# Regrouping the high-part weight buffers of the column-pair phase: two wide buffers for seven-product quads, two narrow ones for direct quads, with new reuse waits

A Trainium2 kernel in raw Bass, reviewed for correctness before it was run.

## The reference

~~~python
import math
import jax, jax.numpy as jnp
from jax import lax
import numpy as np
D_MODEL = 4096
BATCH = 1
SEQ = 256
DEPTH = 1
MLA_HEADS = 16
Q_LORA_RANK = 1024
KV_LORA_RANK = 512
QK_NOPE_DIM = 128
QK_ROPE_DIM = 64
QK_HEAD_DIM = QK_NOPE_DIM + QK_ROPE_DIM
V_HEAD_DIM = 128
MLA_WIDTH = MLA_HEADS * V_HEAD_DIM
ROPE_THETA = 10000.0
Q_BLOCK = 128
DIL_GROUPS = ((128, 1), (512, 4), (2048, 16))
N_DIL_GROUPS = 3
DSWA_HEADS_PER_GROUP = 8
DSWA_HEADS = N_DIL_GROUPS * DSWA_HEADS_PER_GROUP
DSWA_HEAD_DIM = 128
DSWA_QKV_WIDTH = DSWA_HEADS * DSWA_HEAD_DIM
DSWA_WIDTH = DSWA_HEADS_PER_GROUP * DSWA_HEAD_DIM
REL_BUCKETS = 32
REL_MAX_DISTANCE = 1024
DEEPNORM_ALPHA = (2.0 * DEPTH) ** 0.25
DEEPNORM_BETA = (8.0 * DEPTH) ** -0.25
LN_EPS = 1e-5
RMS_EPS = 1e-6
NEG_INF = -1e30
IN_SPLITS = (
    Q_LORA_RANK,
    KV_LORA_RANK + QK_ROPE_DIM,
    DSWA_QKV_WIDTH,
    DSWA_QKV_WIDTH,
    DSWA_QKV_WIDTH,
    MLA_WIDTH,
    DSWA_WIDTH,
    D_MODEL,
    D_MODEL,
)
IN_WIDTH = sum(IN_SPLITS)
IN_OFFSETS = tuple(int(v) for v in np.cumsum(IN_SPLITS)[:-1])
DSWA_V_START = IN_OFFSETS[3]
DSWA_V_END = IN_OFFSETS[4]
kernel_name = "hybrid_mla_dilated_window_encoder_layer"
def layer_norm(x, g, b):
    xf = x.astype(jnp.float32)
    mu = jnp.mean(xf, axis=-1, keepdims=True)
    xc = xf - mu
    var = jnp.mean(xc * xc, axis=-1, keepdims=True)
    return (xc * lax.rsqrt(var + LN_EPS) * g.astype(jnp.float32) + b.astype(jnp.float32)).astype(x.dtype)
def rms_norm(x, g):
    xf = x.astype(jnp.float32)
    y = xf * lax.rsqrt(jnp.mean(xf * xf, axis=-1, keepdims=True) + RMS_EPS)
    return (y * g.astype(jnp.float32)).astype(x.dtype)
def rope(t, cos, sin):
    half = t.shape[-1] // 2
    t1 = t[..., :half].astype(jnp.float32)
    t2 = t[..., half:].astype(jnp.float32)
    return jnp.concatenate([t1 * cos - t2 * sin, t2 * cos + t1 * sin], axis=-1).astype(t.dtype)
def t5_bucket(rel):
    nb = REL_BUCKETS // 2
    max_exact = nb // 2
    n = jnp.abs(rel)
    nf = jnp.maximum(n, 1).astype(jnp.float32)
    large = max_exact + (jnp.log(nf / max_exact) / math.log(REL_MAX_DISTANCE / max_exact)
                         * (nb - max_exact)).astype(jnp.int32)
    large = jnp.minimum(large, nb - 1)
    return jnp.where(rel > 0, nb, 0) + jnp.where(n < max_exact, n, large)
def mla_attention(q_a, kv_a, q_a_norm_g, w_q_b, kv_a_norm_g, w_kv_b):
    B, S, _ = q_a.shape
    q = (rms_norm(q_a, q_a_norm_g) @ w_q_b).reshape(B, S, MLA_HEADS, QK_HEAD_DIM)
    q_nope, q_pe = q[..., :QK_NOPE_DIM], q[..., QK_NOPE_DIM:]
    c_kv, k_pe = kv_a[..., :KV_LORA_RANK], kv_a[..., KV_LORA_RANK:]
    kv = (rms_norm(c_kv, kv_a_norm_g) @ w_kv_b).reshape(B, S, MLA_HEADS, QK_NOPE_DIM + V_HEAD_DIM)
    k_nope, v = kv[..., :QK_NOPE_DIM], kv[..., QK_NOPE_DIM:]
    pos = jnp.arange(S, dtype=jnp.float32)
    inv_freq = 1.0 / (ROPE_THETA ** (jnp.arange(0, QK_ROPE_DIM, 2, dtype=jnp.float32) / QK_ROPE_DIM))
    ang = pos[:, None] * inv_freq[None, :]
    cos, sin = jnp.cos(ang), jnp.sin(ang)
    q_pe = rope(q_pe, cos[None, :, None, :], sin[None, :, None, :])
    k_pe = rope(k_pe, cos[None], sin[None])
    scale = QK_HEAD_DIM ** -0.5
    n_blk = S // Q_BLOCK
    def to_blocks(t):
        return jnp.moveaxis(t.reshape(B, n_blk, Q_BLOCK, t.shape[2], t.shape[3]), 1, 0)
    def attend(blk):
        qn_b, qp_b = blk
        s = (jnp.einsum('bqhd,bkhd->bhqk', qn_b, k_nope)
             + jnp.einsum('bqhd,bkd->bhqk', qp_b, k_pe)).astype(jnp.float32) * scale
        p = jax.nn.softmax(s, axis=-1)
        return jnp.einsum('bhqk,bkhd->bqhd', p.astype(v.dtype), v)
    o = lax.map(attend, (to_blocks(q_nope), to_blocks(q_pe)))
    return jnp.moveaxis(o, 0, 1).reshape(B, S, MLA_WIDTH)
def dilated_band_attention(q, k, v, bias_tab, window, dil):
    B, S, H, Dh = q.shape
    half = window // (2 * dil)
    L = -(-S // (half * dil)) * half
    nb = L // half
    Sp = L * dil
    pad = ((0, 0), (0, Sp - S), (0, 0), (0, 0))
    def to_res(t):
        return jnp.pad(t, pad).reshape(B, L, dil, H, Dh).transpose(0, 2, 1, 3, 4)
    def band(t):
        widths = [(0, 0), (0, 0), (half, half)] + [(0, 0)] * (t.ndim - 3)
        tb = jnp.pad(t, widths).reshape(t.shape[:2] + (nb + 2, half) + t.shape[3:])
        return jnp.concatenate([tb[:, :, :-2], tb[:, :, 1:-1], tb[:, :, 2:]], axis=3)
    qr = to_res(q).reshape(B, dil, nb, half, H, Dh)
    kb = band(to_res(k))
    vb = band(to_res(v))
    valid = (jnp.arange(Sp) < S).reshape(L, dil).T[None]
    kvalid = band(valid)
    steps = jnp.arange(3 * half)[None, :] - half - jnp.arange(half)[:, None]
    in_band = jnp.abs(steps) <= half
    bias = jnp.transpose(bias_tab[t5_bucket(steps * dil)], (2, 0, 1)).astype(jnp.float32)
    s = jnp.einsum('brnqhd,brnkhd->brnhqk', qr, kb).astype(jnp.float32) * (Dh ** -0.5) + bias
    mask = in_band & kvalid[:, :, :, None, None, :]
    s = jnp.where(mask, s, NEG_INF)
    m = jnp.max(s, axis=-1, keepdims=True)
    p = jnp.exp(s - m)
    den = jnp.sum(p, axis=-1, keepdims=True)
    o = jnp.einsum('brnhqk,brnkhd->brnqhd', (p / den).astype(v.dtype), vb)
    lse = (m + jnp.log(den))[..., 0]
    o = o.reshape(B, dil, L, H, Dh).transpose(0, 2, 1, 3, 4).reshape(B, Sp, H, Dh)[:, :S]
    lse = lse.transpose(0, 1, 2, 4, 3).reshape(B, dil, L, H).transpose(0, 2, 1, 3).reshape(B, Sp, H)[:, :S]
    return o, lse
def dilated_mixture(dq, dk, dv, rel_bias):
    B, S, _ = dq.shape
    q = dq.reshape(B, S, DSWA_HEADS, DSWA_HEAD_DIM)
    k = dk.reshape(B, S, DSWA_HEADS, DSWA_HEAD_DIM)
    v = dv.reshape(B, S, DSWA_HEADS, DSWA_HEAD_DIM)
    outs, lses = [], []
    for g, (window, dil) in enumerate(DIL_GROUPS):
        hs = slice(g * DSWA_HEADS_PER_GROUP, (g + 1) * DSWA_HEADS_PER_GROUP)
        o, lse = dilated_band_attention(q[:, :, hs], k[:, :, hs], v[:, :, hs], rel_bias[:, hs], window, dil)
        outs.append(o)
        lses.append(lse)
    w = jax.nn.softmax(jnp.stack(lses, axis=0), axis=0)
    mix = jnp.sum(w[..., None] * jnp.stack(outs, axis=0).astype(jnp.float32), axis=0)
    return mix.astype(dq.dtype).reshape(B, S, DSWA_WIDTH)
def setup_inputs(seed: int = 0) -> dict:
    key = jax.random.key(seed)
    ks = jax.random.split(key, 16)
    f32 = jnp.float32
    x = jax.random.normal(ks[0], (BATCH, SEQ, D_MODEL), f32)
    emb_ln_g = 1.0 + 0.02 * jax.random.normal(ks[1], (D_MODEL,), f32)
    emb_ln_b = 0.02 * jax.random.normal(ks[2], (D_MODEL,), f32)
    rel_bias = 0.5 * jax.random.normal(ks[3], (REL_BUCKETS, DSWA_HEADS), f32)
    col_scale = jnp.ones((IN_WIDTH,), f32).at[DSWA_V_START:DSWA_V_END].set(DEEPNORM_BETA)
    w_in = jax.random.normal(ks[4], (DEPTH, D_MODEL, IN_WIDTH), f32) * (D_MODEL ** -0.5) * col_scale
    q_a_norm_g = 1.0 + 0.02 * jax.random.normal(ks[5], (DEPTH, Q_LORA_RANK), f32)
    w_q_b = jax.random.normal(ks[6], (DEPTH, Q_LORA_RANK, MLA_HEADS * QK_HEAD_DIM), f32) * (Q_LORA_RANK ** -0.5)
    kv_a_norm_g = 1.0 + 0.02 * jax.random.normal(ks[7], (DEPTH, KV_LORA_RANK), f32)
    kv_col_scale = jnp.tile(jnp.concatenate([jnp.ones((QK_NOPE_DIM,), f32),
                                             jnp.full((V_HEAD_DIM,), DEEPNORM_BETA, f32)]), MLA_HEADS)
    w_kv_b = (jax.random.normal(ks[8], (DEPTH, KV_LORA_RANK, MLA_HEADS * (QK_NOPE_DIM + V_HEAD_DIM)), f32)
              * (KV_LORA_RANK ** -0.5) * kv_col_scale)
    w_o_mla = jax.random.normal(ks[9], (DEPTH, MLA_WIDTH, D_MODEL), f32) * (MLA_WIDTH ** -0.5) * DEEPNORM_BETA
    w_o_dswa = jax.random.normal(ks[10], (DEPTH, DSWA_WIDTH, D_MODEL), f32) * (DSWA_WIDTH ** -0.5) * DEEPNORM_BETA
    w_out = jax.random.normal(ks[11], (DEPTH, D_MODEL, D_MODEL), f32) * (D_MODEL ** -0.5) * DEEPNORM_BETA
    ln_g = 1.0 + 0.02 * jax.random.normal(ks[12], (DEPTH, D_MODEL), f32)
    ln_b = 0.02 * jax.random.normal(ks[13], (DEPTH, D_MODEL), f32)
    return {"x": x, "emb_ln_g": emb_ln_g, "emb_ln_b": emb_ln_b, "rel_bias": rel_bias,
            "w_in": w_in, "q_a_norm_g": q_a_norm_g, "w_q_b": w_q_b, "kv_a_norm_g": kv_a_norm_g,
            "w_kv_b": w_kv_b, "w_o_mla": w_o_mla, "w_o_dswa": w_o_dswa, "w_out": w_out,
            "ln_g": ln_g, "ln_b": ln_b}
def reference(x, emb_ln_g, emb_ln_b, rel_bias, w_in, q_a_norm_g, w_q_b, kv_a_norm_g,
              w_kv_b, w_o_mla, w_o_dswa, w_out, ln_g, ln_b):
    h = layer_norm(x, emb_ln_g, emb_ln_b)
    for l in range(DEPTH):
        proj = h @ w_in[l]
        q_a, kv_a, dq, dk, dv, g_mla, g_dswa, r_mla, r_dswa = jnp.split(proj, IN_OFFSETS, axis=-1)
        a = mla_attention(q_a, kv_a, q_a_norm_g[l], w_q_b[l], kv_a_norm_g[l], w_kv_b[l])
        y_mla = (a * jax.nn.silu(g_mla)) @ w_o_mla[l]
        b = dilated_mixture(dq, dk, dv, rel_bias)
        y_dswa = (b * jax.nn.silu(g_dswa)) @ w_o_dswa[l]
        merged = jax.nn.sigmoid(r_mla) * y_mla + jax.nn.sigmoid(r_dswa) * y_dswa
        out = merged @ w_out[l]
        h = layer_norm(DEEPNORM_ALPHA * h + out, ln_g[l], ln_b[l])
    return h
_drawn_inputs = setup_inputs
def setup_inputs(seed=0):
    import zlib
    import numpy as np
    out = dict(_drawn_inputs(seed))
    spreads = {}
    factors = {'emb_ln_g': 2.775,
     'emb_ln_b': 2.823,
     'rel_bias': 8.0,
     'w_in': 4.713,
     'q_a_norm_g': 8.0,
     'w_q_b': 8.0,
     'kv_a_norm_g': 8.0,
     'w_kv_b': 7.679,
     'w_o_mla': 8.0,
     'w_o_dswa': 7.627,
     'w_out': 5.752,
     'ln_g': 2.875,
     'ln_b': 2.879}
    for name, (base, spread) in spreads.items():
        noise = np.random.default_rng([zlib.crc32(name.encode()), seed]).standard_normal(out[name].shape)
        drawn = base * np.exp(spread * noise) if base else spread * noise
        out[name] = __import__('jax').numpy.asarray(drawn.astype(out[name].dtype))
    for name, factor in factors.items():
        out[name] = (out[name] * factor).astype(out[name].dtype)
    return out
~~~

## The kernel before

This version passed the check below.

Parts that the change does not touch are left out, as marked.

~~~python
import numpy as np
from contextlib import ExitStack, contextmanager
import concourse.bass as bass
from concourse import mybir
F32 = mybir.dt.float32
F32R = mybir.dt.float32r
ALU = mybir.AluOpType
ACT = mybir.ActivationFunctionType
AX = mybir.AxisListType
P = 128
D = 4096
SEQ = 256
TT = SEQ // P
Q_RANK, KV_RANK = 1024, 512
MLA_HEADS, NOPE, ROPE, HD = 16, 128, 64, 128
QHD = NOPE + ROPE
MLA_W = MLA_HEADS * HD
GROUPS = ((128, 1), (512, 4), (2048, 16))
NG, GH = len(GROUPS), 8
DS_W = GH * HD
QKV_W = NG * DS_W
BUCKETS, MAX_DIST = 32, 1024
ALPHA = 2.0 ** 0.25
LN_EPS, RMS_EPS, NEG = 1e-5, 1e-6, -1e30
MLA_SCALE, DS_SCALE = QHD ** -0.5, HD ** -0.5
COL_QA = 0
COL_KVA = COL_QA + Q_RANK
COL_DQ = COL_KVA + KV_RANK + ROPE
COL_DK = COL_DQ + QKV_W
COL_DV = COL_DK + QKV_W
COL_GM = COL_DV + QKV_W
COL_GD = COL_GM + MLA_W
COL_RM = COL_GD + DS_W
COL_RD = COL_RM + D
RES, LEN = TT, P
NDR, NDL = 2 * RES - 1, 2 * LEN - 1
ROWLEN = NDR * NDL
PITCH = 768
CW = 512
RING = 4
XPARTS = D // CW
AHEAD = 3
Z_CUTS = (0, 2, 4, 8, 16, 24, 32)
WARM = 3
KT = D // P
QUAD = CW // HD
UNIT_Q = 2 * QHD
KV_PAIRS, OTHER_PAIRS, GATE_PAIRS = 6, 2, 7
PAIRS = KV_PAIRS + OTHER_PAIRS + GATE_PAIRS
QUADS = KT // 2
BLOCK_COLS = [COL_DK + CW * n for n in range(2 * KV_PAIRS)] + [COL_GM + CW, COL_GM + 2 * CW, COL_GM + 3 * CW, COL_RD + 7 * CW] \
    + [COL_RM + CW + CW * n for n in range(2 * GATE_PAIRS)]
K_BLOCK, V_BLOCK, GM_BLOCK = 0, KV_PAIRS, 2 * KV_PAIRS
RM_BLOCK = GM_BLOCK + 2 * OTHER_PAIRS
RD_BLOCKS = [RM_BLOCK + GATE_PAIRS + n for n in range(GATE_PAIRS)] + [GM_BLOCK + 3]
SEVEN = tuple(range(2, QUADS - 1, 2))
NQ = PAIRS * QUADS
RAWS, HIS = 4, 3
def is_seven(g):
    return g % QUADS in SEVEN
def hi_buffer(g):
    return 0 if g == 0 else (g + 1) % HIS
def sevens_before(g):
    return sum(is_seven(n) for n in range(g))
def splits_before(g):
    return g + sevens_before(g)
def pair_loads(p):
    return [(0, 2, BLOCK_COLS[2 * p])] if BLOCK_COLS[2 * p + 1] == BLOCK_COLS[2 * p] + CW else \
        [(i, 1, BLOCK_COLS[2 * p + i]) for i in range(2)]
def quad_arrivals(g):
    return 16 * sum(len(pair_loads(n // QUADS)) for n in range(g % RAWS, g + 1, RAWS))
def gated_pieces(p):
    if p < KV_PAIRS + OTHER_PAIRS - 1:
        return ()
    return (1, 2) if p == KV_PAIRS + OTHER_PAIRS - 1 else (1, 2, 4)
def gated_before(p):
    return sum(len(gated_pieces(n)) for n in range(p))
def positions():
    t, p = np.meshgrid(np.arange(TT), np.arange(P), indexing="ij")
    return TT * p + t
def rope_table():
    inv = np.float32(1.0) / (np.float32(10000.0) ** (np.arange(0, ROPE, 2, dtype=np.float32) / np.float32(ROPE)))
    ang = (positions().astype(np.float32)[:, :, None] * inv[None, None, :].astype(np.float32)).astype(np.float32)
    cos, sin = np.cos(ang.astype(np.float64)), np.sin(ang.astype(np.float64))
    both = np.stack([np.concatenate([cos, cos], -1), np.concatenate([-sin, sin], -1)], 0)
    return np.ascontiguousarray(both.transpose(2, 0, 1, 3).astype(np.float32))
def bucket_table():
    dr, dl = np.meshgrid(np.arange(NDR) - (RES - 1), np.arange(NDL) - (LEN - 1), indexing="ij")
    rel = (RES * dl + dr).reshape(-1)
    nb = BUCKETS // 2
    exact = nb // 2
    n = np.abs(rel)
    large = exact + (np.log(np.maximum(n, 1) / exact) / np.log(MAX_DIST / exact) * (nb - exact)).astype(np.int64)
    b = np.where(rel > 0, nb, 0) + np.where(n < exact, n, np.minimum(large, nb - 1))
    table = np.zeros((BUCKETS + NG, rel.size), np.float32)
    table[b, np.arange(rel.size)] = 1.0
    for g, (window, dil) in enumerate(GROUPS):
        ok = (n % dil == 0) & (n <= window // 2)
        table[BUCKETS + g] = np.where(ok, 0.0, NEG)
    return np.ascontiguousarray(table[:, ::-1])
class Chunk:
    def __init__(self, w, col, per, left, slots, kt, width, side):
        self.w, self.col, self.per, self.left = w, col, per, left
        self.slots, self.kt, self.width, self.side = slots, kt, width, side
class Section:
    def __init__(self, name, turns, chunks):
        self.name, self.turns, self.chunks = name, turns, chunks
        self.per_slot, self.per_chunk = sum(c.slots for c in chunks), len(chunks)
def sections():
    def full(col, per, side, w="in"):
# ... lines 111 to 148 left out
    for s in out:
        s.slot0, s.chunk0 = slot, chunk
        slot += s.per_slot * (s.turns or 1)
        chunk += s.per_chunk * (s.turns or 1)
        assert s.slot0 % RING == 0 and s.per_slot % RING == 0
        assert s.turns is None or s.per_chunk % 2 == 0
    return out, slot, chunk
SECTIONS, NSLOTS, NCHUNKS = sections()
SEC = {s.name: s for s in SECTIONS}
def at(i, per, base):
    return base if i is None else i * per + base
@contextmanager
def turns(nc, engine, section):
    if section.turns is None:
        yield None
    else:
        with nc.Fori(0, section.turns, engines=(engine.engine,), hint_back_edge=True) as i:
            yield i
def slots_of(section):
    n = 0
    for ci, c in enumerate(section.chunks):
        for j in range(c.slots):
            yield c, ci, j, n
            n += 1
class Steps:
# ... lines 174 to 177 left out
    def leave(self, turns_):
        if self.i is not None:
            assert self.n - self.base == self.per, (self.sem, self.n - self.base)
            self.n = self.base + self.per * turns_
# ... lines 182 to 187 left out
VECTOR_STEPS = {"mla": 3, "dswa": 36, "out": 8}
POOL_STEPS = {"mla": 2}
T_STEPS = (("qa0", 6), ("qa0", 10), ("qa0", 14), ("kva0", 4), ("kva0", 8), ("kva0", 12), ("kva1", 12))
LAST_BLOCKS = D // CW
LAST_STORES = tuple((t, first, n) for t in range(TT) for first, n in ((0, 1), (1, 2), (3, 2), (5, 2), (7, 1)))
ROWS_LO = 32
ROWS = ROWS_LO + 3
def z_piece_of(k):
    return [n for n, end in enumerate(Z_CUTS[1:]) if k < end][0]
def bias_dmas(head):
    return TT if head < QUAD else 1
def bias_arrivals(head):
    return 16 * sum(bias_dmas(n) for n in range(head + 1) if n % 2 == head % 2)
def program(nc, x, emb_g, emb_b, rel_bias, w_in, qa_g, w_qb, kva_g, w_kvb, w_om, w_od, w_out, ln_g, ln_b, out):
    ident_c = nc.inline_tensor(np.eye(P, dtype=np.float32), name="identity_const").ap()
    rope_c = nc.inline_tensor(rope_table(), name="rope_const").ap()
    bucket_c = nc.inline_tensor(bucket_table(), name="bucket_const").ap()
    group_c = nc.inline_tensor(np.repeat(np.eye(NG, dtype=np.float32), GH, axis=1), name="group_const").ap()
    blocks_d = nc.dram_tensor("pair_blocks", (2 * PAIRS, P, TT, CW), F32).ap()
    bias_rows_d = nc.dram_tensor("bias_rows", (NG * GH, PITCH), F32).ap()
    with ExitStack() as ctx:
        K = 1024
        base = (nc.sbuf_base + 31) // 32 * 32
        OPER = base
        RINGS = OPER + 64 * K
        R_A = RINGS + 48 * K
        R_B = R_A + 32 * K
        R_C = R_B + 16 * K
        SMALL = R_C + 32 * K
        def sb(name, at_, shape, dt=F32):
            return nc.alloc_sbuf_tensor_at(name, shape, dt, offset=at_).ap()
        oper_hi = sb("oper_hi", OPER, [P, KT, SEQ], F32R)
        oper_lo = sb("oper_lo", OPER + 32 * K, [P, KT, SEQ], F32R)
        w_raw = sb("w_raw", RINGS, [P, RING, 2 * CW])
        w_hi = sb("w_hi", RINGS + 16 * K, [P, RING, 2 * CW], F32R)
        w_lo = sb("w_lo", RINGS + 32 * K, [P, RING, 2 * CW], F32R)
        x_sb = sb("x_sb", R_A, [P, TT, D])
        am_hi = sb("am_hi", R_A, [P, MLA_HEADS, SEQ], F32R)
        am_lo = sb("am_lo", R_A + 16 * K, [P, MLA_HEADS, SEQ], F32R)
        resid = sb("resid", R_A, [P, TT, D])
        bucket_sb = sb("bucket_sb", R_B, [BUCKETS + NG, ROWLEN])
        rowsb = sb("rowsb", R_B + 4 * K, [NG * GH, PITCH])
        relb = sb("relb", R_B + 8 * K, [BUCKETS + NG, NG * GH])
        t_hi = sb("t_hi", R_A, [P, len(SEVEN), 4, P], F32R)
        t_lo = sb("t_lo", R_A + 14 * K, [P, len(SEVEN), 4, P], F32R)
        h_pair = sb("h_pair", R_A + 28 * K, [P, 2, SEQ])
        t_val = sb("t_val", R_A + 30 * K, [P, 4, P])
        q_raw = [sb(f"q_raw{n}", at_, [P, 4, CW]) for n, at_ in enumerate((R_B, R_B + 8 * K, RINGS + 32 * K, RINGS + 40 * K))]
        q_low = [sb(f"q_low{n}", at_, [P, 4, CW], F32R) for n, at_ in enumerate((R_B, R_B + 8 * K, RINGS + 32 * K, RINGS + 40 * K))]
        q_hi = [sb(f"q_hi{n}", at_, [P, 7, CW], F32R) for n, at_ in enumerate((R_C, RINGS, RINGS + 14 * K))]
        q_sum = [sb(f"q_sum{n}", R_C + 32 * K + 3328 + n * 6 * K, [P, 3, CW]) for n in range(2)]
        q_sum_low = [sb(f"q_sum_low{n}", R_C + 32 * K + 3328 + n * 6 * K, [P, 3, CW], F32R) for n in range(2)]
        c_first = sb("c_first", R_A + 28 * K, [P, 2, CW])
        c_sb = [c_first[:, 0, :], c_first[:, 1, :], sb("c_third", R_C + 14 * K, [P, CW]), sb("c_fourth", RINGS + 28 * K, [P, CW])]
        qa_hi = sb("qa_hi", R_B, [P, Q_RANK // P, SEQ], F32R)
        qa_lo = sb("qa_lo", R_B + 8 * K, [P, Q_RANK // P, SEQ], F32R)
        b_hi = sb("b_hi", R_B, [P, GH, SEQ], F32R)
        b_lo = sb("b_lo", R_B + 8 * K, [P, GH, SEQ], F32R)
        ln_g_row = sb("ln_g_row", R_B, [P, D])
        h_val = sb("h_val", R_C, [P, 4, SEQ])
        gm_sb = sb("gm_sb", R_C, [P, TT, MLA_W])
        gm_sig = sb("gm_sig", R_A, [P, 3, TT, CW])
        kva_hi = sb("kva_hi", R_C + 16 * K, [P, KV_RANK // P, SEQ], F32R)
        kva_lo = sb("kva_lo", R_C + 20 * K, [P, KV_RANK // P, SEQ], F32R)
        qa_sb = sb("qa_sb", R_C + 24 * K, [P, TT, Q_RANK])
        q_sb = sb("q_sb", R_C + 24 * K, [P, TT, 2, QHD])
        v_sb = sb("v_sb", R_C + 27 * K, [P, TT, 2, HD])
        qn_hi = sb("qn_hi", R_C + 29 * K, [P, 2, SEQ], F32R)
        a_sb = sb("a_sb", R_C, [P, TT, CW])
        dv_sb = sb("dv_sb", R_C + 4 * K, [P, TT, CW])
        dqT = sb("dqT", R_C + 8 * K, [P, QUAD, SEQ])
        dkT = sb("dkT", R_C + 12 * K, [P, QUAD, SEQ])
        o_sb = sb("o_sb", R_C + 16 * K, [P, NG, TT, QUAD, HD])
        gate_sb = sb("gate_sb", R_C + 28 * K, [P, TT, CW])
        dk_sb = sb("dk_sb", R_C + 28 * K, [P, TT, CW])
        ln_raw = sb("ln_raw", R_C, [ROWS, D])
        ln_rows_sb = sb("ln_rows_sb", R_C + 16 * K, [ROWS, D], F32R)
        o = SMALL
        ident = sb("ident", o, [P, P])
        rope_sb = sb("rope_sb", o + 512, [P, 2, TT, ROPE])
        kpeT = sb("kpeT", o + 1536, [P, SEQ], F32R)
        NV = 2 * KT + Q_RANK // P + KV_RANK // P
        gains = sb("gains", o + 2560, [P, NV])
        stat = sb("stat", o + 2880, [P, 16])
        pair = sb("pair", o + 3264, [P, TT, 2])
        m_sb = sb("m_sb", o + 2944, [P, NG, TT * QUAD])
        den_sb = sb("den_sb", o + 3040, [P, NG, TT * QUAD])
        big_m = sb("big_m", o + 3136, [P, TT * QUAD])
        wgt = sb("wgt", o + 3168, [P, NG, TT * QUAD])
        row_stats = sb("row_stats", o + 3296, [P, 2 * TT])
        TAIL = o + 3328
        vecs = sb("vecs", TAIL, [NV, P])
        bn = sb("bn", TAIL + 512, [P, TT, D // CW, 6])
        kva_sb = sb("kva_sb", TAIL + 1024, [P, TT, KV_RANK + ROPE])
        ropet = sb("ropet", TAIL + 6 * K, [P, TT, ROPE])
        junk = sb("junk", TAIL + 7 * K, [P, Q_RANK])
        n_val = sb("n_val", TAIL + 7 * K, [P, 4, SEQ])
        kn_hi = sb("kn_hi", TAIL, [P, 2, SEQ], F32R)
        gated = sb("gated", TAIL, [P, TT, 2, HD])
# ... lines 287 to 292 left out
        probsT = sb("probsT", TAIL + 8 * K, [P, 2, TT, SEQ])
        qrope = sb("qrope", R_C + 31 * K, [P, TT, 2, ROPE])
        bias_sb = sb("bias_sb", TAIL, [P, 2, TT * SEQ])
        s_sb = sb("s_sb", TAIL + 4 * K, [P, TT * SEQ])
# ... lines 297 to 306 left out
        acc = [ctx.enter_context(nc.psum_tensor(f"acc{n}", [P, TT, CW], F32)) for n in range(2)]
        BK = [ctx.enter_context(nc.psum_tensor(f"bank{n}", [P, CW], F32)) for n in range(4)]
        bA, bB, bC, bD = BK
        def sem(name):
            return ctx.enter_context(nc.semaphore(name))
        w_loaded = [sem(f"w_loaded{n}") for n in range(RING)]
        w_hi_ready, w_lo_ready, slot_done, acc_free = (sem(n) for n in ("w_hi_ready", "w_lo_ready", "slot_done", "acc_free"))
        x_loaded = [sem(f"x_loaded{n}") for n in range(XPARTS)]
        consts_loaded, bias_in = sem("consts_loaded"), sem("bias_in")
# ... lines 316 to 334 left out
        (r_sig, merged, mT_ps, m_hi, m_lo, h_done, ln_zeroed, ln_raw_loaded, ln_hi, ln_lo,
         last_ps, last_taken, shift_ready, shift_ps, shift_rows_ready, offsets_ps, y_done, stored) = (
            sem(n) for n in ("r_sig", "merged", "mT_ps", "m_hi", "m_lo", "h_done",
                             "ln_zeroed", "ln_raw_loaded", "ln_hi", "ln_lo", "last_ps", "last_taken", "shift_ready", "shift_ps",
                             "shift_rows_ready", "offsets_ps", "y_done", "stored"))
        q_loaded = [sem(f"q_loaded{n}") for n in range(RAWS)]
        (t_step, t_made, t_hi_ready, t_lo_ready, sum_step, sums_ready, q_hi_ready, q_lo_ready, quad_done, p1_out, u_done, c_done,
         c_gated, blocks_stored, fourth_stored, raw_free, sig_m_loaded, sig_d_loaded) = (
            sem(n) for n in ("t_step", "t_made", "t_hi_ready", "t_lo_ready", "sum_step", "sums_ready", "q_hi_ready", "q_lo_ready",
                             "quad_done", "p1_out", "u_done", "c_done", "c_gated", "blocks_stored", "fourth_stored", "raw_free",
                             "sig_m_loaded", "sig_d_loaded"))
        emb_loaded, x_again, ln_g_loaded = ([sem(f"{name}{n}") for n in range(2)] for name in ("emb_loaded", "x_again", "ln_g_loaded"))
# ... lines 347 to 366 left out
        def slot_index(section, i, n):
            return at(i, section.per_slot, section.slot0 + n)
        def chunk_index(section, i, ci):
            return at(i, section.per_chunk, section.chunk0 + ci)
        def wait_slot_done(engine, section, i, n):
            engine.wait_ge(slot_done, at(i, section.per_slot, section.slot0 + n + 1))
        def wait_before_rewrite(engine, semaphore, section, i, n):
            if i is not None or section.slot0 + n >= RING:
                engine.wait_ge(semaphore, at(i, section.per_slot, section.slot0 + n - RING + 1))
        def merge_block(i, c):
            return 0 if i is not None else {"yd6": 6, "yd_last": 7}[c.side]
        def merged_tiles(i, c, j):
            return bass.ds(i * 4 + 2 * (j - 2), 2) if i is not None else slice(4 * merge_block(i, c) + 2 * (j - 2), 4 * merge_block(i, c) + 2 * (j - 1))
        def chunk_ahead(si, n):
            s = SECTIONS[si]
            if n < s.per_slot:
                return [c for c, ci, j, m in slots_of(s) if m == n][0]
            if si + 1 == len(SECTIONS) or s.name == "start":
                return None
            c = SECTIONS[si + 1].chunks[0]
            assert s.turns is None or (c.kt, c.width) == (s.chunks[0].kt, s.chunks[0].width)
            return c
        @block.sync
        def _(sp):
# ... lines 391 to 394 left out
            def quad_loads():
                for g in range(NQ):
# ... lines 397 to 399 left out
                    elif g in (2, 3):
                        sp.wait_ge(slot_done, SEC["start"].per_slot - (2 if g == 2 else 0))
                    elif g >= RAWS and (g - RAWS) % QUADS == 0:
                        sp.wait_ge(quad_done, g - RAWS + 1)
                    elif g >= RAWS:
                        sp.wait_ge(raw_free, g - RAWS - (g - RAWS) // QUADS)
                    for i, n, col in pair_loads(p):
                        rows = w_in[0][2 * q * P:(2 * q + 2) * P, col:col + n * CW]
                        sp.dma_start(q_raw[g % RAWS].rearrange("p (a i) n -> p a (i n)", a=2)[:, :, i * CW:(i + n) * CW],
                                     rows.rearrange("(a p) n -> p a n", p=P)).then_inc(q_loaded[g % RAWS], 16)
                sp.wait_ge(quad_done, NQ - 2)
            for s in SECTIONS:
                if s.name == "gates":
                    quad_loads()
                with turns(nc, sp, s) as i:
                    first = [c.col if i is None else sp.snap(i * c.per + c.col) for c in s.chunks]
                    bare = [m for c, _, j, m in slots_of(s) if i is not None and j == 0 and c.col == 0]
                    for c, ci, j, n in slots_of(s):
                        if n not in bare:
                            wait_before_rewrite(sp, w_lo_ready, s, i, n + 1 if n + 1 in bare else n)
                        if s.name == "gates" and n == 3:
                            sp.wait_ge(quad_done, NQ - 1)
                        rows = weights[c.w][j * c.kt * P:(j + 1) * c.kt * P]
                        cols = rows[:, bass.ds(first[ci], c.width)]
# ... lines 424 to 429 left out
        def _(pe):
            def product(s, i, c, ci, j, n):
                if j == 0 and (i is not None or s.chunk0 + ci >= 2):
                    pe.wait_ge(acc_free, at(i, s.per_chunk, s.chunk0 + ci - 1))
                pe.wait_ge(w_lo_ready, at(i, s.per_slot, s.slot0 + n + 1))
                hi, lo = left[c.left]
                result = acc[(s.chunk0 + ci) % 2]
                for a in range(c.kt):
# ... lines 438 to 441 left out
                    for t in range(TT):
# ... lines 443 to 445 left out
                        ins = pe.matmul(y, lo[:, k, tok(t)], wh, start=False, stop=last)
                ins.then_inc(slot_done, 1)
            def three(y, hi, lo, wh, wl, start, stop):
                pe.matmul(y, hi, wh, start=start, stop=False)
                pe.matmul(y, hi, wl, start=False, stop=False)
                return pe.matmul(y, lo, wh, start=False, stop=stop)
            def direct_quad(p, q):
# ... lines 453 to 456 left out
                if q:
# ... lines 458 to 461 left out
                    for i, t, a in parts:
                        y, k = banks[2 * i + t], 2 * q + a
                        pe.matmul(y, oper_hi[:, k, tok(t)], hi[:, 2 * a + i, :], start=False, stop=False)
                        ins = pe.matmul(y, oper_lo[:, k, tok(t)], hi[:, 2 * a + i, :], start=False, stop=q == QUADS - 1 and a == 1)
                    ins.then_inc(quad_done, 1)
                    return
                for i in range(2):
                    for t in range(TT):
# ... lines 470 to 474 left out
                        for a in range(2):
                            k = 2 * q + a
                            ins = three(banks[2 * i + t], oper_hi[:, k, tok(t)], oper_lo[:, k, tok(t)], hi[:, 2 * a + i, :],
                                        raw_lo[:, 2 * a + i, :], a == 0, False)
                ins.then_inc(quad_done, 1)
            def seven_quad(p, q):
                g, n = p * QUADS + q, SEVEN.index(q)
# ... lines 482 to 503 left out
                three(p7, t_hi[:, n, 1, :], t_lo[:, n, 1, :], hi[:, 5, :], sum_lo[:, 1, :], first, last)
                three(p6, t_hi[:, n, 2, :], t_lo[:, n, 2, :], hi[:, 6, :], sum_lo[:, 2, :], first, last).then_inc(quad_done, 1)
            def column_pairs():
                pe.wait_ge(nT_val, KV_RANK // P)
# ... lines 508 to 539 left out
            def first_product(j, c):
# ... lines 541 to 554 left out
                for a in range(2):
                    for t in range(TT):
                        y, k = acc[0][:, t, :], 2 * j + a
                        ins = pe.matmul(y, oper_lo[:, k, tok(t)], wh[a], start=False, stop=k == KT - 1)
                ins.then_inc(slot_done, 1)
            def bias_rows():
                pe.wait_ge(bias_in, 64)
# ... lines 562 to 668 left out
            def side(s, i, c, ci, j):
# ... lines 670 to 691 left out
                elif c.side in ("mla", "mla_kv", "mla_last"):
                    step = j + 4 if c.side == "mla_kv" else j
                    unit = i if i is not None else MLA_HEADS // 2 - (1 if c.side == "mla_last" else 2)
                    mla_side(step, unit + 1, unit * 2 + 1, unit * 2 + SEC["mla"].chunk0)
                elif c.side[:3] == "att":
                    att(int(c.side[3]), i, j, chunk_index(s, i, ci))
# ... lines 698 to 719 left out
            for s in SECTIONS:
                if s.name == "gates":
                    column_pairs()
                with turns(nc, pe, s) as i:
                    for c, ci, j, n in slots_of(s):
# ... lines 725 to 735 left out
                        if s.name == "out0":
                            pe.wait_ge(m_lo, j + 1)
                        if s is SECTIONS[-1] and j >= c.slots - RING:
                            if j == c.slots - RING:
                                last_slots(s, j)
# ... lines 741 to 753 left out
                elif e >= 7:
                    pe.wait_ge(y_done, e - 6)
                pe.matmul(offsets(t, n), shift_rows[:, tok(t)], ln_rows_sb[:, n * CW:(n + 1) * CW],
                          start=True, stop=True).then_inc(offsets_ps, 1)
            shift_to_rows(0)
            for n in range(7):
                offset_block(0, n)
            shift_to_rows(1)
            offset_block(0, 7)
            for n in range(LAST_BLOCKS):
                offset_block(1, n)
        @block.scalar
        def _(act):
            act.dma_start(vecs[0:KT, :], emb_g.rearrange("(k p) -> k p", p=P)).then_inc(consts_loaded, 16)
            act.dma_start(vecs[KT:2 * KT, :], emb_b.rearrange("(k p) -> k p", p=P)).then_inc(consts_loaded, 16)
            act.dma_start(vecs[2 * KT:2 * KT + 8, :], qa_g[0].rearrange("(k p) -> k p", p=P)).then_inc(consts_loaded, 16)
            act.dma_start(vecs[2 * KT + 8:NV, :], kva_g[0].rearrange("(k p) -> k p", p=P)).then_inc(consts_loaded, 16)
            act.dma_start(ident, ident_c).then_inc(consts_loaded, 16)
            def split_hi(s, i, c, n):
                act.wait_ge(w_loaded[n % RING], at(i, s.per_slot // RING * 16, ((s.slot0 + n) // RING + 1) * 16))
                wait_before_rewrite(act, slot_done, s, i, n)
                w = c.kt * c.width
                act.activation(w_hi[:, n % RING, 0:w], w_raw[:, n % RING, 0:w], ACT.Copy).then_inc(w_hi_ready, 1)
            def root(event):
                act.wait_ge(var_ready, event)
                act.activation(stat[:, 2:4], stat[:, 0:2], ACT.Sqrt).then_inc(sqrt_ready, 1)
            def hT_pair(b):
                act.wait_ge(hT_ps, b + 1)
                for a in range(2):
                    k = 2 * b + a
                    if k >= 4:
                        act.wait_ge(hT_lo, k - 3)
                    act.activation(h_val[:, k % 4, :], BK[b % 4][:, a * SEQ:(a + 1) * SEQ], ACT.Identity,
                                   scale=gains[:, k:k + 1], bias=gains[:, KT + k:KT + k + 1]).then_inc(hT_val, 1)
            def sums_of_squares(src, width, event):
                for t in range(TT):
                    if event or t:
                        act.wait_ge(sumsq_ready, TT * event + t)
                    act.activation(junk[:, 0:width], src[:, t, 0:width], ACT.Square,
                                   accum_out=stat[:, 4 + t:5 + t]).then_inc(sumsq_ready, 1)
            def t_high(n):
                act.wait_ge(t_made, n + 1)
                act.activation(t_hi[:, n, :, :], t_val[:, :, :], ACT.Copy).then_inc(t_hi_ready, 1)
            def quad_high(g):
                r, h = g % RAWS, hi_buffer(g)
                if g >= HIS:
                    act.wait_ge(quad_done, g - HIS + 1)
                elif g == 1:
                    act.wait_ge(w_lo_ready, SEC["start"].per_slot)
                    act.wait_ge(slot_done, SEC["start"].per_slot - 1)
                elif g == 2:
                    act.wait_ge(quad_done, 1)
                if is_seven(g):
                    act.wait_ge(sums_ready, sevens_before(g) + 1)
                else:
                    act.wait_ge(q_loaded[r], quad_arrivals(g))
                act.activation(q_hi[h][:, 0:4, :], q_raw[r][:, :, :], ACT.Copy).then_inc(q_hi_ready, 1)
                if is_seven(g):
                    act.activation(q_hi[h][:, 4:7, :], q_sum[sevens_before(g) % 2][:, :, :], ACT.Copy).then_inc(q_hi_ready, 1)
            def first_product_out(p):
                act.wait_ge(quad_done, p * QUADS + QUADS - 1)
                if p:
                    act.wait_ge(fourth_stored, 16 * p)
                    act.wait_ge(blocks_stored, 32 * p)
                act.activation(c_sb[0], mixed_banks(p)[0], ACT.Copy).then_inc(p1_out, 1)
            def gate_pair(p):
                for n in gated_pieces(p):
                    c = {1: c_sb[3], 2: c_sb[2], 4: c_first[:, :, :]}[n]
                    act.wait_ge(c_done, 4 * p + n)
                    act.activation(c, c, ACT.Sigmoid).then_inc(c_gated, 1)
            def column_pairs():
                for g in range(NQ):
                    p, q = g // QUADS, g % QUADS
                    if p and q == 1:
                        first_product_out(p - 1)
                    quad_high(g)
                    if p and q == 2:
                        gate_pair(p - 1)
                first_product_out(PAIRS - 1)
                act.wait_ge(quad_done, NQ - 1)
                for n in range(AHEAD):
                    split_hi(SEC["gates"], None, SEC["gates"].chunks[0], n)
                gate_pair(PAIRS - 1)
            def norm_val(gain0, b, event):
                act.wait_ge(nT_ps, event + 1)
                for a in range(2):
                    k = 2 * b + a
                    if event >= 2:
                        act.wait_ge(nT_lo, 2 * event + a - 3)
                    act.activation(n_val[:, (2 * event + a) % 4, :], BK[event % 2][:, a * SEQ:(a + 1) * SEQ], ACT.Identity,
                                   scale=gains[:, gain0 + k:gain0 + k + 1]).then_inc(nT_val, 1)
            def mla_side(step, u1, h1, amd):
                if step == 1:
                    act.wait_ge(qnT_ps, u1)
                    act.activation(qn_hi[:, :, :].rearrange("p a b -> p (a b)"), bA[:, :], ACT.Copy).then_inc(qn_hi_ready, 1)
                    act.wait_ge(qpT_ps, u1)
                    for half in range(2):
# ... lines 851 to 869 left out
            def att(g, i, j):
                kw = SEQ if g == 0 else P
                if j == 2:
                    for n, (dst, bank) in enumerate(((dkT, bA), (dqT, bC))):
                        act.wait_ge(dT_ps, at(i, 4 * NG, 4 * g + 2 * n + 1))
                        act.activation(dst[:, 0:2, :], bank[:, :].rearrange("p (a b) -> p a b", a=2), ACT.Copy).then_inc(dTA_ready, 1)
# ... lines 876 to 888 left out
            def side(s, i, c, ci, j, n):
# ... lines 890 to 924 left out
                elif c.side in ("mla", "mla_kv", "mla_last"):
                    step = j + 4 if c.side == "mla_kv" else j
                    unit = i if i is not None else MLA_HEADS // 2 - (1 if c.side == "mla_last" else 2)
                    heads = bass.ds(unit * 2, 2) if i is not None else slice(2 * unit, 2 * unit + 2)
                    mla_side(step, unit + 1, unit * 2 + 1, am_hi[:, heads, :])
                elif c.side[:3] == "att":
# ... lines 931 to 986 left out
        def _(dve):
            steps = Steps(dve, vector_step)
            def split_lo(s, i, c, n):
                dve.wait_ge(w_hi_ready, at(i, s.per_slot, s.slot0 + n + 1))
                wait_before_rewrite(dve, slot_done, s, i, n)
                w = c.kt * c.width
                dve.tensor_tensor(w_lo[:, n % RING, 0:w], w_raw[:, n % RING, 0:w], w_hi[:, n % RING, 0:w].bitcast(F32),
# ... lines 994 to 1044 left out
            def quad_sums(g):
# ... lines 1046 to 1048 left out
                if m >= 2:
                    before = [n for n in range(g) if is_seven(n)][-2]
                    dve.wait_ge(quad_done, before + 1)
                a21 = raw[:, 1:2, :].broadcast_to([P, 2, CW])
                dve.tensor_tensor(out_[:, 0:2, :], a21, raw[:, 3::-3, :], ALU.add).then_inc(sum_step, 1)
# ... lines 1054 to 1057 left out
            def quad_low(g):
                r, h = g % RAWS, hi_buffer(g)
                dve.wait_ge(q_hi_ready, splits_before(g) + 1)
                dve.tensor_tensor(q_low[r], q_raw[r], q_hi[h][:, 0:4, :].bitcast(F32), ALU.subtract).then_inc(q_lo_ready, 1)
                if is_seven(g):
                    m = sevens_before(g) % 2
                    dve.wait_ge(q_hi_ready, splits_before(g) + 2)
                    dve.tensor_tensor(q_sum_low[m], q_sum[m], q_hi[h][:, 4:7, :].bitcast(F32), ALU.subtract).then_inc(q_lo_ready, 1)
            def mixed_out(p):
                p1, p6, p7, p5 = mixed_banks(p)
# ... lines 1068 to 1075 left out
            def direct_out(p):
                p2, p3, p4, x = direct_banks(p)
                c0, c1, c2, c3 = c_sb
                dve.wait_ge(quad_done, (p + 1) * QUADS)
                dve.wait_ge(u_done, 4 * (p + 1))
                dve.tensor_tensor(c3, x, c3, ALU.subtract).then_inc(c_done, 1)
# ... lines 1082 to 1084 left out
            def column_pairs():
                for g in range(NQ):
# ... lines 1087 to 1097 left out
                    if g == 1:
                        dve.wait_ge(slot_done, SEC["start"].per_slot)
                        dve.tensor_copy(qa_sb[:, :, CW:2 * CW], acc[1][:, :, :]).then_inc(acc_free, 1)
                mixed_out(PAIRS - 1)
# ... lines 1102 to 1206 left out
            def side(s, i, c, ci, j, n):
# ... lines 1208 to 1280 left out
                elif c.side == "ym" and j == 0:
                    wait_slot_done(dve, s, i, n - 1)
                    if s.name != "merge0":
                        dve.wait_ge(sig_m_loaded, at(i, 16, 16 if i is not None else 16 * GATE_PAIRS))
                    dve.tensor_tensor(ym, prev[:, :, :], sig_m, ALU.mult).then_inc(acc_free, 1)
                elif c.side in ("yd", "yd6", "yd_last"):
# ... lines 1287 to 1330 left out
            def residual(s, i, n, block0, prev):
                dve.wait_ge(slot_done, at(i, s.per_slot, s.slot0 + n))
                blocks = SEC["out"].per_chunk
                dve.wait_ge(h_done, at(i, blocks, block0 + 1))
                cols = bass.ds(i * (blocks * CW) + block0 * CW, CW) if i is not None else slice(block0 * CW, (block0 + 1) * CW)
                y = resid[:, :, cols]
                dve.scalar_tensor_tensor(out=y, in0=y, scalar=ALPHA, in1=prev[:, :, :], op0=ALU.mult,
                                         op1=ALU.add).then_inc(acc_free, 1)
                dve.wait_ge(acc_free, at(i, blocks, SEC["out0"].chunk0 + block0 + 1))
                part = bass.ds(i * blocks + block0, 1) if i is not None else slice(block0, block0 + 1)
                for t in range(TT):
# ... lines 1342 to 1481 left out
        def _(pool):
# ... lines 1483 to 1525 left out
            pool.wait_ge(blocks_stored, 32 * PAIRS)
            pool.wait_ge(quad_done, NQ)
            for k in range(3):
                pool.dma_start(gm_sb[:, :, (k + 1) * CW:(k + 2) * CW], blocks_d[GM_BLOCK + k]).then_inc(gm_loaded, 16)
# ... lines 1530 to 1559 left out
            for n in range(D // CW):
# ... lines 1561 to 1563 left out
                if n == GATE_PAIRS:
                    break
                pool.wait_ge(acc_free, SEC["merge0"].chunk0 + 2 * n + 1)
                pool.dma_start(sig_m[:, :, :], blocks_d[RM_BLOCK + n]).then_inc(sig_m_loaded, 16)
            first = SEC["out0"].slot0
# ... lines 1569 to 1572 left out
            for n in range(D // CW):
                cols = slice(n * CW, (n + 1) * CW)
                pool.wait_ge(slot_done, first + (KT // 2) * n)
                if n >= 2:
                    pool.wait_ge(h_done, n - 1)
                pool.dma_start(resid[:, :, cols], x_rows[:, :, cols]).then_inc(x_again[n % 2], 16)
                for row, vec in enumerate((emb_g, emb_b)):
                    pool.dma_start(emb_rows[n % 2][:, row, :], vec[cols].rearrange("(a n) -> a n", a=1).broadcast_to([P, CW])
                                   ).then_inc(emb_loaded[n % 2], 16)
                pool.wait_ge(slot_done, first + (KT // 2) * n + 3)
                pool.dma_start(ln_g_row[:, cols], ln_g[0:1, cols].broadcast_to([P, CW])).then_inc(ln_g_loaded[n % 2], 16)
                if n == 2:
                    pool.wait_ge(ln_zeroed, 1)
                    for at_ in (0, ROWS_LO):
                        pool.dma_start(ln_raw[at_:at_ + 2, :], ln_g[0:1, :].broadcast_to([2, D])).then_inc(ln_raw_loaded, 16)
                        pool.dma_start(ln_raw[at_ + 2:at_ + 3, :], ln_b[0:1, :]).then_inc(ln_raw_loaded, 16)
def kernel(x, emb_ln_g, emb_ln_b, rel_bias, w_in, q_a_norm_g, w_q_b, kv_a_norm_g, w_kv_b, w_o_mla, w_o_dswa, w_out,
           ln_g, ln_b):
# ... lines 1591 to 1597 left out
    for name, value in given.items():
        a = np.ascontiguousarray(value)
        arrays[f"in_{name}"] = a
        args.append(nc.dram_tensor(f"in_{name}", a.shape, mybir.dt.from_np(a.dtype), kind="ExternalInput").ap())
    out = nc.dram_tensor("out_h", (1, SEQ, D), F32, kind="ExternalOutput").ap()
# ... lines 1603 to 1605 left out
~~~

## The change

The column-pair phase rotated three seven-plane `q_hi` buffers, although direct quads fill only four planes. The change gives the seven-product quads two wide buffers and the direct quads two narrow ones, in nearly the same SBUF space, so that the scalar engine can split weights further ahead of the tensor engine. `hi_user_before` finds the previous user of a buffer, and `quad_high` waits for exactly that quad. `c_fourth` moves up by 2 KiB to make room.

~~~diff
--- before.py
+++ after.py
@@ -54,13 +54,18 @@
 RM_BLOCK = GM_BLOCK + 2 * OTHER_PAIRS
 RD_BLOCKS = [RM_BLOCK + GATE_PAIRS + n for n in range(GATE_PAIRS)] + [GM_BLOCK + 3]
 SEVEN = tuple(range(2, QUADS - 1, 2))
 NQ = PAIRS * QUADS
-RAWS, HIS = 4, 3
+RAWS = 4
 def is_seven(g):
     return g % QUADS in SEVEN
 def hi_buffer(g):
-    return 0 if g == 0 else (g + 1) % HIS
+    if is_seven(g):
+        return sevens_before(g) % 2
+    return 0 if g == 0 else 2 + (g - sevens_before(g) + 1) % 2
+def hi_user_before(g):
+    users = [n for n in range(g) if hi_buffer(n) == hi_buffer(g)]
+    return users[-1] if users else None
 def sevens_before(g):
     return sum(is_seven(n) for n in range(g))
 def splits_before(g):
     return g + sevens_before(g)
@@ -233,13 +238,13 @@
         h_pair = sb("h_pair", R_A + 28 * K, [P, 2, SEQ])
         t_val = sb("t_val", R_A + 30 * K, [P, 4, P])
         q_raw = [sb(f"q_raw{n}", at_, [P, 4, CW]) for n, at_ in enumerate((R_B, R_B + 8 * K, RINGS + 32 * K, RINGS + 40 * K))]
         q_low = [sb(f"q_low{n}", at_, [P, 4, CW], F32R) for n, at_ in enumerate((R_B, R_B + 8 * K, RINGS + 32 * K, RINGS + 40 * K))]
-        q_hi = [sb(f"q_hi{n}", at_, [P, 7, CW], F32R) for n, at_ in enumerate((R_C, RINGS, RINGS + 14 * K))]
+        q_hi = [sb(f"q_hi{n}", at_, [P, w, CW], F32R) for n, (at_, w) in enumerate(((R_C, 7), (RINGS, 7), (RINGS + 14 * K, 4), (RINGS + 22 * K, 4)))]
         q_sum = [sb(f"q_sum{n}", R_C + 32 * K + 3328 + n * 6 * K, [P, 3, CW]) for n in range(2)]
         q_sum_low = [sb(f"q_sum_low{n}", R_C + 32 * K + 3328 + n * 6 * K, [P, 3, CW], F32R) for n in range(2)]
         c_first = sb("c_first", R_A + 28 * K, [P, 2, CW])
-        c_sb = [c_first[:, 0, :], c_first[:, 1, :], sb("c_third", R_C + 14 * K, [P, CW]), sb("c_fourth", RINGS + 28 * K, [P, CW])]
+        c_sb = [c_first[:, 0, :], c_first[:, 1, :], sb("c_third", R_C + 14 * K, [P, CW]), sb("c_fourth", RINGS + 30 * K, [P, CW])]
         qa_hi = sb("qa_hi", R_B, [P, Q_RANK // P, SEQ], F32R)
         qa_lo = sb("qa_lo", R_B + 8 * K, [P, Q_RANK // P, SEQ], F32R)
         b_hi = sb("b_hi", R_B, [P, GH, SEQ], F32R)
         b_lo = sb("b_lo", R_B + 8 * K, [P, GH, SEQ], F32R)
@@ -795,15 +800,13 @@
                 act.wait_ge(t_made, n + 1)
                 act.activation(t_hi[:, n, :, :], t_val[:, :, :], ACT.Copy).then_inc(t_hi_ready, 1)
             def quad_high(g):
                 r, h = g % RAWS, hi_buffer(g)
-                if g >= HIS:
-                    act.wait_ge(quad_done, g - HIS + 1)
-                elif g == 1:
+                if hi_user_before(g) is not None:
+                    act.wait_ge(quad_done, hi_user_before(g) + 1)
+                elif g:
                     act.wait_ge(w_lo_ready, SEC["start"].per_slot)
-                    act.wait_ge(slot_done, SEC["start"].per_slot - 1)
-                elif g == 2:
-                    act.wait_ge(quad_done, 1)
+                    act.wait_ge(slot_done, SEC["start"].per_slot)
                 if is_seven(g):
                     act.wait_ge(sums_ready, sevens_before(g) + 1)
                 else:
                     act.wait_ge(q_loaded[r], quad_arrivals(g))
~~~

## The check

The check is the build for the chip, then a run in the instruction-level simulator with its race detector on. The run must end, and the outputs must be finite and agree with the reference within bounds. The ways it can end:

A. it passes
B. a data race: two accesses to the same memory (SBUF, PSUM or DRAM) that nothing orders, a PSUM bank conflict among them
C. a semaphore race: a wait that different increments can meet, or an increment or clear that is not ordered with a wait and can change what the wait sees
D. deadlock or hang: instructions wait on each other for ever, whether the build finds the cycle, the simulator stops, or the run times out
E. NaN or inf turns up in an output or on the way
F. wrong values: finite, but they differ from the reference by more than the check allows
G. a read of memory that was never written or still holds another tile's data, or an access out of bounds
H. the build refuses the kernel: no space, an operand or instruction that the hardware rules do not allow, or a check of the builder such as low-precision accumulation
I. the chip stops the program with an error

## The review, before the run

**Layout.** A plane is 2 KiB.
- `q_hi[0]` is R_C..+14K, and `c_third` follows it at +14K.
- `q_hi[1]` is RINGS+0..14K, `q_hi[2]` is RINGS+14..22K and `q_hi[3]` is RINGS+22..30K.
- `c_fourth` is RINGS+30..32K, and `q_raw[2]` starts at +32K.
- Nothing overlaps within the phase. Only sevens touch planes 4..6, and they map to buffers 0 and 1. Direct quads index at most plane 3.

**First use.**
- g=0 takes buffer 0 without a wait, as before.
- g=1, 3 and 4 are the first users of buffers 2, 3 and 1. Each waits for `w_lo_ready` and `slot_done` at `SEC["start"].per_slot`. That covers the readers of `w_raw` and `w_hi`, and is stricter than the old wait.
- g=2 reuses buffer 0 and waits for `quad_done` 1. Safe.

**Reuse inside the phase.**
- The sequence is 0,2,0,3,1,2,0,3,1,…
- Across a pair boundary, g=15 takes buffer 3, g=16 takes 2 and g=17 takes 3 again. g=17 therefore waits for `quad_done` 16.
- Every wait names the last user's completion. The vector engine's read in `quad_low` precedes that completion as long as each quad waits for its low parts; that wait is in omitted lines, and the old code relied on it too.

**Deadlock.** The `quad_done` wait in `quad_high(g)` is always on an older quad, whose high part was issued earlier on the same in-order queue. The g=1 wait for all start slots closes no visible cycle, because the start section precedes `column_pairs()` on the tensor engine.

**Counts.** Increments of `q_hi_ready`, `q_lo_ready` and `quad_done` are unchanged, with one `quad_done` per quad and NQ = 15·16 = 240. `splits_before` still matches the issue order.

**Hand-over to the gates section.** This is the place that deserves the least trust. The following code is unchanged and was tuned to the old rotation:
- `act.wait_ge(quad_done, NQ - 1)`
- `for n in range(AHEAD): split_hi(SEC["gates"], None, ...)`

In the old version, `hi_buffer(239)` was 240 % 3 = 0, in R_C. Quad 239 could still be running while RINGS was reused.

In the new version, quad 239 has q=15, so it is direct. `sevens_before(239)` = 15·7 = 105, and the buffer is 2 + (239−105+1) % 2 = 3. That is RINGS+22..30K.

The early splits write `w_hi` slots 0, 1 and 2, with `w_hi` based at RINGS+16K and 4 KiB per slot. Slot 1 is RINGS+20..24K and slot 2 is RINGS+24..28K. A full slot 1 overlaps plane 0 of `q_hi[3]`. Slot 2 lies inside `q_hi[3]` whatever its width.

The wait for 239 proves only quads 0..238. The other waits on the path do not help:
- `first_product_out(14)` waits for `quad_done` 14·16+15 = 239 and for stores of earlier pairs.
- `split_hi` waits for `w_loaded`. Its loads are released by `sp.wait_ge(quad_done, NQ - 2)`.
- `wait_before_rewrite` on `slot_done` asks for at most slot0−1 for n ≤ 2, which PE reached before the column pairs.
- The vector engine's wait for all 240 quads in `direct_out(14)` is not on this path.

ScalarE's writes are therefore unordered with PE's reads of `hi[:, 2 * a + i, :]` in quad 239. As the Trainium skill (The Big Picture) says, engines run in parallel and only semaphores order them. The loads start while quad 238 runs, so an overlap in time is likely too. Waiting for `NQ` would close it.

**Sync loads at the hand-over.** `w_raw` slots 0..2 cover RINGS+0..12K. The last user of buffer 1 is quad 236, which is done at 238. Slot 3 touches buffer 2, whose last user is 237, covered by its wait for 239. Safe.

**Numerics and build.** The arithmetic is unchanged. `HIS` is gone from all visible code. Corrupted weights would follow from the overlap, but the detector should report it first.

A 3%, B 92%, C 0.5%, D 1%, E 0.5%, F 1.5%, G 0.5%, H 0.5%, I 0.5%
Forecast: B

## The result

The version failed with a data race.

~~~text
RaceCondition: Single-core race (core 0)
WRITE(w_hi_52) without proper synchronization with prior op READ(q_hi3_76) which is PE instruction #6282, but this WRITE is only synchronized with PE instructions through #6269.
Prior Instruction I-8798 :  PE Matmult out=[dt.float32@bank1_set:[[512, 128], [1, 512]]] in=[dt.float32r@q_hi3_76_set:[[2048, 128], [1, 512]], dt.float32r@oper_hi_49_set+7808:[[8192, 128], [1, 128]]] start_tensor_calc=False stop_tensor_calc=False tile_size=(128, 128) tile_position=(0, 0) 
Current Instruction I-13702 : ACT Activation wait:S[slot_done]>=62 out=[dt.float32r@w_hi_52_set+1024:[[4096, 128], [1, 1024]]] in=[dt.float32@w_raw_51_set+1024:[[4096, 128], [1, 1024]], 0, 1, 0] func=ActivationFunctionType.Copy  update:S[w_hi_ready]++1
~~~

## The repair

A later version passed the same check. Against the failing version:

~~~diff
--- before.py
+++ after.py
@@ -829,18 +829,20 @@
                     p, q = g // QUADS, g % QUADS
                     if p and q == 1:
                         first_product_out(p - 1)
                     quad_high(g)
                     if p and q == 2:
                         gate_pair(p - 1)
                 first_product_out(PAIRS - 1)
                 act.wait_ge(quad_done, NQ - 1)
                 for n in range(AHEAD):
+                    if n == 1:
+                        act.wait_ge(quad_done, NQ)
                     split_hi(SEC["gates"], None, SEC["gates"].chunks[0], n)
                 gate_pair(PAIRS - 1)
             def norm_val(gain0, b, event):
                 act.wait_ge(nT_ps, event + 1)
                 for a in range(2):
                     k = 2 * b + a
                     if event >= 2:
                         act.wait_ge(nT_lo, 2 * event + a - 3)
                     act.activation(n_val[:, (2 * event + a) % 4, :], BK[event % 2][:, a * SEQ:(a + 1) * SEQ], ACT.Identity,
~~~

## Why

**The cause.** The diff changes which buffer the last quad uses, and code it leaves alone depended on the old choice. In `column_pairs()`, ScalarE waits with `act.wait_ge(quad_done, NQ - 1)` and then runs `split_hi` for three gates slots. With NQ = 15·16 = 240, that wait proves quads 0 to 238 finished. It says nothing of quad 239.

Before the change, `(g + 1) % HIS` gave quad 239 buffer 0 at R_C. Quad 238 had buffer 2 at RINGS+14K, so a wait for 239 completions was exactly enough to free the high-part buffers in the `RINGS` area.

After the change, quad 239 has q = 15, which is not in `SEVEN`. `sevens_before(239)` is 15·7 = 105, and `2 + (239 - 105 + 1) % 2` is 3. Buffer 3 is four planes of 2 KiB at RINGS+22K to RINGS+30K.

`w_hi` starts at RINGS+16K with 4 KiB per slot:
- Slot 0 is 16–20K. It lies inside `q_hi[2]` (14–22K), whose last user is quad 237. It is safe after 239 completions.
- Slot 1 is 20–24K. It covers plane 0 of `q_hi[3]`.
- Slot 2 is 24–28K. It covers planes 1 and 2 of `q_hi[3]`.

**The message.**
- The write starts at `w_hi` element 1024 and covers 1024 elements, which is all of slot 1.
- Its wait is `slot_done>=62`. With `slot0 + n - RING + 1` = 62 and `slot0` a multiple of 4, n is 1 and `slot0` is 64. This is the second early split.
- The read takes `q_hi3` from element 0, which is plane 0. Its `oper_hi` offset 7808 is 30·256 + 128, so k = 30, which gives q = 15 and a = 0.
- Quads with q = 15 fall in buffer 3 in every even pair. All of them except 239 lie before the 239 completions that ScalarE waited for, so the read belongs to quad 239.
- The checker finds the write ordered only through PE #6269, while the read is #6282.

The other waits on ScalarE's path do not reach further. `first_product_out(14)` also waits for 239. The split's `slot_done` wait concerns slots used before the column pairs. The loads behind `w_loaded` are released at `quad_done` ≥ NQ − 2.

**The repair.** The shown hunk adds `if n == 1: act.wait_ge(quad_done, NQ)`. The last matmul of quad 239 makes that count, so ScalarE writes slot 1 only after all of PE's reads of `q_hi[3]`. ScalarE runs in order, so the same wait covers slot 2. Slot 0 may still start one quad early, which the layout allows.

This cures the fault, because it adds the missing order between reader and writer. It closes no cycle: the scalar engine has already issued quad 239's high part by then, and the repaired version ran to a pass. Every added line of the repair serves this fault.

**Not settled.** The run stops at its first race, so slot 2 was not reported; that it raced as well follows from the addresses and the waits only. Whether the values would have come out wrong in the failing version was not run.

## On a chip

Harm is possible: ScalarE could overwrite plane 0 of `q_hi[3]` while TensorE still streams it, putting gate weights into the last pair's sums. The Trainium skill (The Big Picture) says that engines run in parallel and only semaphores order them, and no semaphore in the code orders these writes after quad 239's reads; whether the two really overlap in time on a chip was not run.

## The review in hindsight

The review was right in letter, place and mechanism. The deciding step was to take the unchanged `act.wait_ge(quad_done, NQ - 1)` and evaluate `hi_buffer(239)` under both versions: R_C before, RINGS+22..30K after. It then compared that range with the `w_hi` slots of the early splits. Its statement that "A full slot 1 overlaps plane 0 of `q_hi[3]`" is the pair the tool printed. It also showed why `first_product_out(14)`, the loads and the `slot_done` waits do not help.

One step is looser than the rest. The review says that the writes to "slots 0, 1 and 2" are unordered with quad 239 and that "Waiting for `NQ` would close it", but never works out slot 0. That slot lies at RINGS+16..20K, wholly inside `q_hi[2]`, whose last user is quad 237. It needed no new wait, and the repair leaves it early.

## What to carry to other kernels

When a buffer rotation changes, work out which buffer the last trips land in and compare their addresses with what the next phase writes over the same memory. A hand-over wait of "all but the last" is not enough once the last trip's buffer overlaps the reused area, unless another wait orders that trip's accesses. Unchanged code at the end of a phase can depend on the old rotation, so evaluate the index function at the final trip as well as at the first uses. A tight repair can put the full wait just before the first slot that overlaps the late buffer; check that every earlier slot is free under the weaker wait, and that the count covers every engine that reads the buffer.
